# A change to a kernel

A Trainium2 kernel in Tile. Each change is traced through the code before it is run; then its result is given, and at the end why.

## The inputs

From the reference program:

~~~python
D_MODEL = 1024
BATCH = 1
SEQ = 1024
DEPTH = 1
DEC_BATCH = 1
DEC_SEQ = 32
PAST_LEN = 512
CHUNK = 64
WINDOW = 128
N_HEADS = 8
N_KV_HEADS = 2
HEAD_DIM = 64
ATT_W = N_HEADS * HEAD_DIM
KV_W = N_KV_HEADS * HEAD_DIM
CONV_W = 512
CONV_K = 3
X_HEADS = 4
X_HEAD_DIM = 128
X_W = X_HEADS * X_HEAD_DIM
N_MEM = 256
N_BRANCH = 3
EPS = 1e-6
SPLIT_SIZES = (ATT_W, KV_W, KV_W, ATT_W, CONV_W, CONV_W, CONV_W, CONV_W, X_W, X_W, N_BRANCH * D_MODEL)
IN_W = sum(SPLIT_SIZES)
SPLIT_POINTS = tuple(int(p) for p in np.cumsum(SPLIT_SIZES)[:-1])
kernel_name = 'hybrid_swa_sink_shortconv_memxattn_stream_step'
_drawn_inputs = setup_inputs
def setup_inputs(seed: int = 0) -> dict:
    key = jax.random.key(seed)
    ks = jax.random.split(key, 24)
    f32 = jnp.float32
    win = min(WINDOW, PAST_LEN)
    nrm = lambda k, shape, s: (jax.random.normal(k, shape, f32) * s).astype(f32)
    return {
        'x_prompt': nrm(ks[0], (BATCH, SEQ, D_MODEL), 1.0),
        'x_sample': nrm(ks[1], (DEC_BATCH, DEC_SEQ, D_MODEL), 1.0),
        'cache_attn_k': nrm(ks[2], (DEPTH, DEC_BATCH, win, N_KV_HEADS, HEAD_DIM), 1.0),
        'cache_attn_v': nrm(ks[3], (DEPTH, DEC_BATCH, win, N_KV_HEADS, HEAD_DIM), 1.0),
        'cache_conv': nrm(ks[4], (DEPTH, DEC_BATCH, CONV_K - 1, CONV_W), 1.0),
        'cache_mem_k': nrm(ks[5], (DEPTH, DEC_BATCH, N_MEM, X_HEADS, X_HEAD_DIM), 1.0),
        'cache_mem_v': nrm(ks[6], (DEPTH, DEC_BATCH, N_MEM, X_HEADS, X_HEAD_DIM), 1.0),
        'mem_prompt': nrm(ks[7], (BATCH, N_MEM, D_MODEL), 1.0),
        'norm_g': 1.0 + nrm(ks[8], (DEPTH, D_MODEL), 0.02),
        'w_in': nrm(ks[9], (DEPTH, D_MODEL, IN_W), D_MODEL ** -0.5),
        'attn_sink': nrm(ks[10], (DEPTH, N_HEADS), 0.5),
        'w_pa': nrm(ks[11], (DEPTH, ATT_W, D_MODEL), ATT_W ** -0.5),
        'conv_w': nrm(ks[12], (DEPTH, CONV_K, CONV_W), CONV_K ** -0.5),
        'conv_b': nrm(ks[13], (DEPTH, CONV_W), 0.01),
        'w_pb': nrm(ks[14], (DEPTH, CONV_W, D_MODEL), CONV_W ** -0.5),
        'mem_norm_g': 1.0 + nrm(ks[15], (DEPTH, D_MODEL), 0.02),
        'w_mk': nrm(ks[16], (DEPTH, D_MODEL, X_W), D_MODEL ** -0.5),
        'w_mv': nrm(ks[17], (DEPTH, D_MODEL, X_W), D_MODEL ** -0.5),
        'w_px': nrm(ks[18], (DEPTH, X_W, D_MODEL), X_W ** -0.5),
        'w_out': nrm(ks[19], (DEPTH, D_MODEL, D_MODEL), D_MODEL ** -0.5),
        'final_g': 1.0 + nrm(ks[20], (D_MODEL,), 0.02),
    }
def setup_inputs(seed=0):
    import zlib
    import numpy as np
    out = dict(_drawn_inputs(seed))
    spreads = {}
    factors = {'attn_sink': 8.0,
     'conv_b': 8.0,
     'mem_norm_g': 8.174,
     'final_g': 8.72,
     'cache_attn_k': 2.996}
    for name, (base, spread) in spreads.items():
        noise = np.random.default_rng([zlib.crc32(name.encode()), seed]).standard_normal(out[name].shape)
        drawn = base * np.exp(spread * noise) if base else spread * noise
        out[name] = __import__('jax').numpy.asarray(drawn.astype(out[name].dtype))
    for name, factor in factors.items():
        out[name] = (out[name] * factor).astype(out[name].dtype)
    return out
~~~

## The kernel

This version passes the check below. Parts that the changes do not touch are left out, as marked.

~~~python
import numpy as np
import concourse.bass as bass
import concourse.tile as tile
from concourse import mybir
F32 = mybir.dt.float32
F32R = mybir.dt.float32r
AF = mybir.ActivationFunctionType
ALU = mybir.AluOpType
AX = mybir.AxisListType
PSUM = bass.MemoryType.PSUM
DRAM = bass.MemoryType.DRAM
D = 1024
NP = 1024
NS = 32
NT = NP + NS
H = 264
# ... lines 17 to 21 left out
T_K, T_V, T_Q, T_GA, T_XQ, T_GX = 0, 1, 2, 6, 10, 14
T_CC, T_HH, T_BB, T_GB, T_MG = 18, 22, 26, 30, 34
C_G, C_MG, C_HALF, C_ONE, C_NSL, C_FG, C_IDENT, C_W = 0, 8, 16, 17, 18, 20, 28, 156
B11, T2, B21, T1, T3, B22, T4 = range(7)
def stream_kernel(tc, A, O):
# ... lines 27 to 29 left out
    with ExitStack() as ctx:
        sb = ctx.enter_context(tc.tile_pool(name="sb", bufs=1))
# ... lines 32 to 35 left out
        def move(out, in_):
            out, in_ = (x.bitcast(F32) if x.dtype == F32R else x for x in (out, in_))
            sp.dma_start(out=out, in_=in_)
# ... lines 39 to 45 left out
        AOd, BOd, XOd = (dram(nm, [2, 4, 128, NT], F32R) for nm in ("AOd", "BOd", "XOd"))
        def half(tag, name, dt=F32, bufs=2, shape=(128, 528)):
            return sb.tile(list(shape), dt, name=name, tag=tag, bufs=bufs)
        def s2_tile(name, shape=(128, 528), dt=F32):
            return half("s2", name, dt, 3, shape)
        turns = [0]
        def bank2(name, i=None):
            if i is None:
                i = turns[0] = 1 - turns[0]
            return pp.tile([128, 2, 512], F32, name=name, tag=f"P{i}")
        def bank(name, shape=(128, 512)):
            return pq.tile(list(shape), F32, name=name, tag="Q")
        def xslot(i, name, dt=F32, n=NT):
            return sb.tile([128, n], dt, name=name, tag=f"X{i}")
# ... lines 60 to 70 left out
        def sub_lo(eng, lo, x, hi):
            eng.tensor_tensor(out=lo, in0=x, in1=hi.bitcast(F32), op=ALU.subtract)
        def mm3(out, lh, ll, rh, rl, first, last, free=False):
            pe.matmul(out, lh, rh, start=first, stop=False, skip_group_check=free)
            pe.matmul(out, lh, rl, start=False, stop=False, skip_group_check=free)
            pe.matmul(out, ll, rh, start=False, stop=last, skip_group_check=free)
        def raw_load(src, name, width=512):
            r = sb.tile([128, width], F32, name=name, tag="raw", bufs=5)
            move(out=r, in_=src)
            return r
        lon = [0]
        def w_pair(src, name, eng=None):
            n = src.shape[1]
            hi = sb.tile([128, n], F32R, name=f"wh{name}", tag="whi", bufs=4)
            lo = sb.tile([128, n], F32R, name=f"wl{name}", tag="wlo", bufs=4)
            act.copy(hi, src)
# ... lines 87 to 100 stand in the diff
                a11, a21, a22, a12 = self.raws
                if j == 0:
                    src = a11
                elif j == 1:
                    self.s1 = self.comb(1, a21, a22, ALU.add)
                    src = self.s2 = self.comb(2, self.s1, a11, ALU.subtract)
                elif j == 2:
                    src = a12
                elif j == 3:
                    src = self.s1
                elif j == 4:
                    src = self.comb(3, a11, a21, ALU.subtract)
# ... lines 113 to 117 left out
        jobs, made, at = [], [], [0]
# ... lines 119 to 128 left out
        XA = [[[None, None] for _ in range(7)] for _ in range(2)]
        def quad(t, s, cs):
            if len(cs) == 2:
                return t[:, s * 528:(s + 1) * 528].rearrange("p (c h) -> p c h", c=2)
            return t[:, s * H:(s + 1) * H]
        def pv(ps, cs):
            return ps[:, :, :H] if len(cs) == 2 else ps[:, 0, :H]
        def flat(t, cs):
            return t[:, 0:528].rearrange("p (c h) -> p c h", c=2) if len(cs) == 2 else t[:, 0:H]
        def product(ps, cs, j, w, first, last):
            for i, c in enumerate(cs):
                for k in range(4):
                    kc = slice(k * 128, (k + 1) * 128)
# ... lines 142 to 148 stand in the diff
            turns[0] = one_
            def acc(nm_, i):
# ... lines 151 to 185 stand in the diff
            return lambda i: sb.tile([128, NT], F32, name=f"o{nm}_{i}", tag="O", bufs=4)
        def in_pieces(fa, fb):
            return [A["w_in"][x] for x in (2 * fa, 2 * fb, 2 * fb + 1, 2 * fa + 1)]
        c0, c1, both = (0,), (1,), (0, 1)
        def tanh_half(out, x):
# ... lines 191 to 199 stand in the diff
            act.activation(hi, x, AF.Copy, scale=scale)
            dve.scalar_tensor_tensor(out=lo, in0=x, scalar=scale, in1=hi.bitcast(F32), op0=ALU.mult, op1=ALU.subtract)
            move(out=dst(0), in_=hi)
            move(out=dst(1), in_=lo)
        def q_group(nm, t, dst, scale):
            def done(i, o):
                for s in range(2):
                    sl = slice(s * 528, (s + 1) * 528)
                    split_out(lambda l: dst[t + i, l][:, sl], o[:, sl], scale, f"{nm}{i}{s}", 528)
            return group(nm, both, o_tile(nm), act.copy, done)
        def gate_group(nm, t, dst):
            def done(i, o):
                for s in range(2):
                    x = o[:, s * 528:(s + 1) * 528]
                    g = s2_tile(f"g{nm}{i}{s}")
                    tanh_half(g, x)
                    one_plus(x, g, x)
                move(out=dst[t + i], in_=o)
            return group(nm, both, o_tile(nm), act.copy, done)
        CV = {}
# ... lines 220 to 239 left out
        def conv_out_group(f):
            def done(i, o):
                acc = CV["acc"]
                if i == 0:
                    pool.tensor_tensor(out=acc, in0=acc, in1=o, op=ALU.mult)
                    return
                for s in range(2):
                    sl = slice(s * 528, (s + 1) * 528)
                    g = s2_tile(f"gb{f}{s}")
# ... lines 249 to 255 stand in the diff
                x = o[:, 528:] if i == 0 else o
# ... lines 257 to 264 stand in the diff
                        split_out(lambda l: Kd[l][:, s * 528:(s + 1) * 528], o[:, s * 528:(s + 1) * 528], 1.0,
                                  f"{nm}{s}", 528)
                    return
                move(out=O["attn_v"], in_=o[:, 896:1056])
                for j in range(3):
                    tiles = [4 * j + i for i in range(4)] if j < 2 else [8]
                    n, m = (128, 4) if j < 2 else (NS, 1)
                    ps = bank(f"vt{j}").rearrange("p (a b) -> p a b", a=4)
                    for i, tt in enumerate(tiles):
                        pe.transpose(ps[:n, i, :], o[:, tt * 128:tt * 128 + n], ident)
                    hi = half("pth", f"vh{j}", F32R)[:, :512].rearrange("p (a b) -> p a b", a=4)
                    lo = half("ptl", f"vl{j}", F32R)[:, :512].rearrange("p (a b) -> p a b", a=4)
                    act.copy(hi[:n, :m], ps[:n, :m])
# ... lines 278 to 284 stand in the diff
                for i, a in enumerate(parts):
                    pe.matmul(ps[:w, 2 * j:2 * j + 2], a[:, j * w:(j + 1) * w], one.broadcast_to([128, 2]),
                              start=i == 0, stop=i == len(parts) - 1)
            va = sm.tile([128, 6], F32, name=f"va{nm}", tag="va")
            pv_ = ps[:w, :2 * cols].rearrange("p (j t) -> p j t", t=2)
            dve.tensor_scalar(out=va[:w, :cols].unsqueeze(2), in0=pv_[:, :, 0:1], scalar1=1.0 / D, scalar2=EPS,
                              op0=ALU.mult, op1=ALU.add)
# ... lines 292 to 296 left out
        def r_chunk(parts, nm):
            rs = column_rstd(parts, 6, 88, nm)
            ps = bank2(f"rp{nm}")
            for j in range(6):
                spread(ps[:, j // 3, (j % 3) * 88:(j % 3 + 1) * 88], rs, j, 88)
            r = half("u2", f"R{nm}")
            act.copy(r.rearrange("p (s h) -> p s h", s=2), ps[:, :, :H])
            return r
        def slot(c, j, l):
            return 14 * c + 2 * j + l
        XR = {}
        def x_load(c, tags):
            XR[c] = []
            for kp in range(4):
                t = xslot(tags[kp], f"xr{c}_{kp}")
                move(out=t, in_=A["xT"][c, kp])
                XR[c].append(t)
# ... lines 314 to 378 stand in the diff
            move(out=t, in_=A["memT"][:, i * 512:(i + 1) * 512])
            MT.append(t)
        def mem_scale(i):
            s = s2_tile(f"msq{i}")[:, :512]
            act.activation(s, MT[i], AF.Square)
            if i == 0:
                MS["acc"] = s
            else:
                pool.tensor_tensor(out=MS["acc"], in0=MS["acc"], in1=s, op=ALU.add)
# ... lines 388 to 391 left out
        def mt(k):
            return MT[k // 2][:, (k % 2) * 256:(k % 2 + 1) * 256]
        def mv_step(k, w):
            if k == 0:
                for m in range(2):
                    mps[m] = bank2(f"mvp{m}")[:, 0]
# ... lines 398 to 404 stand in the diff
            MS["rs"] = rs = column_rstd([MS["acc"][:, :256], MS["acc"][:, 256:]], 2, 128, "m")
# ... lines 406 to 422 stand in the diff
        def mk_step(f):
            w = wmk[2 * f:2 * f + 2]
            ps = bank(f"mkp{f}")[:, :256]
            for k in range(8):
                cs = slice((k % 4) * 128, (k % 4 + 1) * 128)
                pe.matmul(ps, w[k // 4][:, cs], mt(k), start=k == 0, stop=k == 7)
# ... lines 429 to 438 stand in the diff
            for j in range(cols):
                act.activation(s2v[:n, j, :w], src[:n, j, :w], AF.Exp, bias=nmx[:n, j:j + 1], scale=scale,
                               accum_out=den[:n, j:j + 1])
        def normalise(s2v, n, w, cols, rd):
            pool.tensor_tensor(out=s2v[:n, :cols, :w], in0=s2v[:n, :cols, :w],
                               in1=rd[:n, :cols].unsqueeze(2).broadcast_to([n, cols, w]), op=ALU.mult)
        def split_pt(ps, nm, n, p=128):
# ... lines 446 to 473 left out
        KV, QT = {}, {}
        class Window:
            def __init__(self, b, t):
                self.b, self.t, self.nm = b, t, f"w{b}_{t}"
# ... lines 478 to 518 left out
            def out(self):
                b, t = self.b, self.t
                vw = KV[b][1]
                _, ga, ao = QT[b, t // 2]
                o = bank(f"o{self.nm}")[:, :256]
                for a in range(self.m):
                    c = slice(a * 256, (a + 1) * 256)
                    mm3(o, vw[:, a, 0], vw[:, a, 1], self.p[0][:, c], self.p[1][:, c], a == 0, a == self.m - 1)
                for kv in range(2):
# ... lines 528 to 534 stand in the diff
                        move(out=AOd[l, t - 1:t + 1, :, q].rearrange("t p n -> p t n"), in_=ao[:, l])
        class WindowSample:
            def load(self):
                ts = slice(NP, NT)
                self.q = half("qh", "qs", F32R)[:, :256].rearrange("p (l t n) -> p l t n", l=2, t=4)
                for l in range(2):
# ... lines 541 to 578 left out
            def out(self):
                h, l = self.p
                o = bank("os")
                mm3(o[:, :256], self.v[:, 0, 0], self.v[:, 0, 1], h[:, :256], l[:, :256], True, False)
                mm3(o[:, :256], self.v[:NS, 1, 0], self.v[:NS, 1, 1], h[:NS, 256:512], l[:NS, 256:512], False, True)
                for kv in range(2):
# ... lines 585 to 591 stand in the diff
        class Cross:
            def __init__(self, h, u):
                self.h, self.u, self.nm = h, u, f"x{h}_{u}"
            def load(self):
                h, u = self.h, self.u
                self.ts = ts = slice(u * 256, (u + 1) * 256)
# ... lines 598 to 616 left out
            def turn(self):
                ps = bank(f"pt{self.nm}")
                for m in range(2):
                    for i in range(2):
                        c = (2 * m + i) * 128
                        pe.transpose(ps[:, c:c + 128], self.s2[:, i, m * 128:(m + 1) * 128], ident)
                self.p = split_pt(ps, self.nm, slice(0, 512))
            def out(self):
                mv = MKV[self.h][1]
                o = bank(f"o{self.nm}")[:, :256]
                for m in range(2):
# ... lines 628 to 634 stand in the diff
                self.g, self.nm = g, f"xs{g}"
            def load(self):
                g, ts = self.g, slice(NP, NT)
                hs = slice(2 * g, 2 * g + 2)
                self.q = half("qh", f"q{self.nm}", F32R)[:, :128].rearrange("p (l h n) -> p l h n", l=2, h=2)
                for l in range(2):
# ... lines 641 to 645 left out
                for nm, src in (("k", A["cmk"][:, g * 512:(g + 1) * 512]), ("v", A["cmv"][g])):
                    st = s2_tile(f"st{nm}{self.nm}")[:, :512]
# ... lines 648 to 661 left out
            def turn(self):
                ps = bank(f"pt{self.nm}")
# ... lines 664 to 668 left out
            def out(self):
                o = bank(f"o{self.nm}")[:, :64].rearrange("p (h n) -> p h n", h=2)
                for m in range(2):
                    for a, b in ((0, 0), (0, 1), (1, 0)):
                        for h in range(2):
                            cs = slice((m * 2 + h) * NS, (m * 2 + h + 1) * NS)
                            hs = slice(m * 256 + h * 128, m * 256 + (h + 1) * 128)
# ... lines 676 to 693 stand in the diff
            add(f"ga{t}", T_GA + t, T_GA + t + 1, gate_group(f"ga{t}", t, GAd))
        n_first = len(G)
        for t in (0, 2):
            add(f"xq{t}", T_XQ + t, T_XQ + t + 1, q_group(f"x{t}", t, XQd, 1.0))
        for t in (0, 2):
            add(f"gx{t}", T_GX + t, T_GX + t + 1, gate_group(f"gx{t}", t, GXd))
        for f in range(4):
            add(f"ch{f}", T_CC + f, T_HH + f, conv_in_group(f))
            add(f"bg{f}", T_BB + f, T_GB + f, conv_out_group(f))
# ... lines 703 to 728 stand in the diff
        move(out=sk, in_=A["sinks"])
        move(out=cw, in_=A["convc"])
        nsk = sb.tile([128, 10], F32, name="nsk")
        pool.tensor_scalar(out=nsk, in0=sk, scalar1=-1.0, scalar2=None, op0=ALU.mult)
        for nm, x in (("sk", sk), ("nsk", nsk)):
            C[nm + "p"] = x[:, 0:8].rearrange("p (t k) -> p t k", t=4)
# ... lines 735 to 742 left out
        steps = [st for g in G[n_first:] for st in g]
        end = events[-1][0] + 1
        for i, st in enumerate(steps):
            st()
            while events and events[0][0] * (len(steps) - 4) <= i * end:
                _, k, what = events.pop(0)
                getattr(units[k], what)()
        assert not events
        XSL = {"a": [0, 1, 2, 3, 14, 15, 16, 17], "z": [4, 5, 6, 7, 18, 19, 20, 21],
               "x": [8, 9, 10, 11, 22, 23, 24, 25], "t": [12, 13, 26, 27]}
        def branch(nm, src, slots):
            t = [[xslot(slots[4 * l + k], f"{nm}{l}{k}", F32R) for k in range(4)] for l in range(2)]
            if src is not None:
                for k in range(4):
# ... lines 757 to 763 stand in the diff
                if n not in yraw:
                    br, f = yseq[n]
                    yraw[n] = raw_load(A["w_p"][8 * br + f], f"rp{br}_{f}")
            for n in range(i, min(i + 3, 24)):
                if n not in ypair:
                    ypair[n] = w_pair(yraw[n], f"p{n}")
# ... lines 770 to 775 left out
        def y_tile(i, bt, last=False):
            br, f = yseq[i]
            wh, wl = y_pair(i)
            sg = sb.tile([128, NT], F32, name=f"s{br}_{f}", tag="O", bufs=4)
            move(out=sg, in_=MGd[8 * br + f])
            for c in range(2):
                ps = bank2(f"y{br}_{f}_{c}")
                for s in range(2):
                    ts = slice(s * 528 + c * H, s * 528 + (c + 1) * H)
                    for k in range(4):
                        kc = slice(k * 128, (k + 1) * 128)
# ... lines 787 to 812 stand in the diff
            for l in range(2):
                nm = f"zo{c}_{j}_{l}"
                if home == "O":
                    t = sb.tile([128, NT], F32R, name=nm, tag="O", bufs=4)
                elif isinstance(home[l], str):
                    out.append([half(home[l], f"{nm}{i}", F32R) for i in range(2)])
                    continue
                else:
                    t = xslot(home[l], nm, F32R)
# ... lines 822 to 833 stand in the diff
        def z_first(c, p):
            z0, z1 = z_pair(c, p)
            z_put(c, B11, p, z0)
            dve.tensor_tensor(out=z0, in0=z1, in1=z0, op=ALU.subtract)
            z_put(c, T1, p, z0)
        def z_second(c, p):
            (z0, z1), (w0, w1) = z_pair(c, p), z_pair(c, 2 + p)
# ... lines 841 to 904 stand in the diff
    return w.reshape(k, 128, n, 128).transpose(2, 1, 0, 3)
def _halves(w):
    return _tiles(w).reshape(-1, 128, 2, 512).transpose(0, 2, 1, 3).reshape(-1, 128, 512)
def _w_in(w_in, heads):
    q, k, v, ga, bb, cc, hh, gb, xq, gx, mg = np.split(
        w_in, [512, 640, 768, 1280, 1792, 2304, 2816, 3328, 3840, 4352], axis=1)
# ... lines 911 to 914 left out
    for kv in range(2):
# ... lines 916 to 926 left out
    lo = 64 * (i // 64)
# ... lines 928 to 949 left out
    cb = x["conv_b"][0].reshape(1, 4, 128).transpose(2, 1, 0)
# ... lines 951 to 953 left out
_OUTS = {"yT": (2, 8, 128, 528), "attn_k": (128, 160), "attn_v": (128, 160), "conv": (128, 4, 4),
# ... lines 955 to 960 left out
    A = {n: nc.dram_tensor(f"in_{n}", v.shape, mybir.dt.from_np(v.dtype), kind="ExternalInput").ap()
         for n, v in arrays.items()}
    O = {n: nc.dram_tensor(f"out_{n}", s, F32, kind="ExternalOutput").ap() for n, s in _OUTS.items()}
# ... lines 964 to 976 left out
~~~

## The check

Each version is built for the chip and then run in the instruction-level simulator with its race detector on. The run must end, and the outputs must be finite and agree with the reference within bounds. A version can fail by a data race, a semaphore race, a deadlock, NaN or inf, wrong values, a read of memory that it has not written, or a refusal by the build. The simulator fills memory that was never written with NaN and refuses most reads of bytes that still belong to an earlier tile. Tile gives a tile its slot at its first write; tiles of one tag take their slots in the order in which the code first writes them, while other ready work may be reordered; a deadlock over slots is found when the kernel is built. The race detector takes semaphore waits and drains, with what follows from them, as order. Queue order serves between TensorE's matmuls and transposes, except in the row-tile case below; on another engine it does not order a compute instruction's write after an earlier compute instruction's read, whatever the distance. It also counts as data races, when nothing orders them, two engines on one PSUM bank and 32-partition quadrant, reads included; two matmuls from different row tiles of one tiling mode into one bank and quadrant; and two Pool instructions in which different Q7 cores both read or both write the same 16 partitions, the cores being counted from each operand's start partition. A wait on an engine's compute instruction covers its earlier compute instructions. Most reads of SBUF or PSUM bytes last written under another tensor's name are refused, padding included.

## Change 1, to the kernel above

~~~diff
--- before.py
+++ after.py
@@ -87,14 +87,14 @@
             sub_lo(eng or pool, lo, src, hi)
             return hi, lo
         class Weights:
-            def __init__(self, nm, pieces, engs=None):
-                self.nm, self.pieces, self.raws, self.engs = nm, pieces, None, engs or [None] * 7
+            def __init__(self, nm, pieces, comb=None, engs=None):
+                self.nm, self.pieces, self.raws, self.eng, self.engs = nm, pieces, None, comb or pool, engs or [pool] * 7
             def load(self):
                 if self.raws is None:
                     self.raws = [raw_load(p, f"r{self.nm}_{i}") for i, p in enumerate(self.pieces)]
             def comb(self, i, a, b, op):
                 s = sb.tile([128, 512], F32, name=f"S{i}_{self.nm}", tag="S", bufs=3)
-                dve.tensor_tensor(out=s, in0=a, in1=b, op=op)
+                self.eng.tensor_tensor(out=s, in0=a, in1=b, op=op)
                 return s
             def make(self, j):
                 self.load()
@@ -142,7 +142,7 @@
                     mm3(ps[:, i, :H], w[0][:, kc], w[1][:, kc], XA[c][j][0][k], XA[c][j][1][k],
                         first and k == 0, last and k == 3, True)
         gn = [0]
-        def group(nm, cs, out_tile, c11, done):
+        def group(nm, cs, out_tile, c11, done, add=False):
             st = {}
             gn[0] += 1
             one_ = gn[0] % 2
@@ -151,35 +151,45 @@
                 if len(cs) == 1 and nm_ in ("pa", "pc"):
                     return bank(f"{nm_}{nm}", (128, 1, 512))
                 return bank2(f"{nm_}{nm}", i)
+            def total(tile, s, ps, first):
+                q = quad(st[tile], s, cs)
+                dve.tensor_tensor(out=q, in0=pv(ps, cs), in1=flat(st["u2"], cs) if first and not add else q, op=ALU.add)
             def s0():
                 st["a"], st["b"] = out_tile(0), out_tile(1)
                 st["pa"] = acc("pa", one_)
                 product(st["pa"], cs, B11, pair(), True, True)
-                act.copy(quad(st["a"], 0, cs), pv(st["pa"], cs))
+                st["u2"] = half("u2", f"u2{nm}")
+                act.copy(flat(st["u2"], cs), pv(st["pa"], cs))
             def s1():
                 p = acc("pb", 1 - one_)
                 product(p, cs, T2, pair(), True, True)
-                st["u2"] = half("u2", f"u2{nm}")
-                dve.tensor_tensor(out=flat(st["u2"], cs), in0=pv(p, cs), in1=quad(st["a"], 0, cs), op=ALU.add)
+                u = flat(st["u2"], cs)
+                dve.tensor_tensor(out=u, in0=pv(p, cs), in1=u, op=ALU.add)
+                if add:
+                    for tile, s in (("b", 1), ("a", 1), ("b", 0)):
+                        q = quad(st[tile], s, cs)
+                        pool.tensor_tensor(out=q, in0=q, in1=u, op=ALU.add)
             def s2():
                 product(st["pa"], cs, B21, pair(), False, True)
-                c11(quad(st["a"], 0, cs), pv(st["pa"], cs))
+                if add:
+                    total("a", 0, st["pa"], False)
+                else:
+                    c11(quad(st["a"], 0, cs), pv(st["pa"], cs))
             def s3():
                 st["pc"] = acc("pc", 1 - one_)
                 product(st["pc"], cs, T1, pair(), True, True)
-                dve.tensor_tensor(out=quad(st["b"], 1, cs), in0=pv(st["pc"], cs), in1=flat(st["u2"], cs), op=ALU.add)
+                total("b", 1, st["pc"], True)
             def s4():
                 st["pd"] = acc("pd", one_)
                 product(st["pd"], cs, T3, pair(), True, True)
-                q = quad(st["b"], 1, cs)
-                dve.tensor_tensor(out=q, in0=pv(st["pd"], cs), in1=q, op=ALU.add)
+                total("b", 1, st["pd"], False)
             def s5():
                 product(st["pc"], cs, B22, pair(), False, True)
-                dve.tensor_tensor(out=quad(st["a"], 1, cs), in0=pv(st["pc"], cs), in1=flat(st["u2"], cs), op=ALU.add)
+                total("a", 1, st["pc"], True)
                 done(0, st["a"])
             def s6():
                 product(st["pd"], cs, T4, pair(), False, True)
-                dve.tensor_tensor(out=quad(st["b"], 0, cs), in0=pv(st["pd"], cs), in1=flat(st["u2"], cs), op=ALU.add)
+                total("b", 0, st["pd"], True)
                 done(1, st["b"])
             return [s0, s1, s2, s3, s4, s5, s6]
         def o_tile(nm):
@@ -191,9 +201,9 @@
             act.activation(out, x, AF.Tanh, scale=0.5)
         def one_plus(out, t, x):
             dve.scalar_tensor_tensor(out=out, in0=t, scalar=1.0, in1=x, op0=ALU.add, op1=ALU.mult)
-        def half_split(hi, lo, x):
-            act.activation(hi, x, AF.Copy, scale=0.5)
-            dve.scalar_tensor_tensor(out=lo, in0=x, scalar=0.5, in1=hi.bitcast(F32), op0=ALU.mult, op1=ALU.subtract)
+        def quarter_split(hi, lo, x):
+            act.activation(hi, x, AF.Copy, scale=0.25)
+            dve.scalar_tensor_tensor(out=lo, in0=x, scalar=0.25, in1=hi.bitcast(F32), op0=ALU.mult, op1=ALU.subtract)
         def split_out(dst, x, scale, nm, n):
             hi = half("pth", f"eh{nm}", F32R)[:, :n]
             lo = half("ptl", f"el{nm}", F32R)[:, :n]
@@ -249,7 +259,7 @@
                     tanh_half(g, o[:, sl])
                     one_plus(g, g, o[:, sl])
                     pool.tensor_tensor(out=g, in0=g, in1=acc[:, sl], op=ALU.mult)
-                    split_out(lambda l: BOd[l, f][:, sl], g, 0.5, f"cb{f}{s}", 528)
+                    split_out(lambda l: BOd[l, f][:, sl], g, 0.25, f"cb{f}{s}", 528)
             return group(f"bg{f}", both, o_tile(f"bg{f}"), act.copy, done)
         def mg_group(nm, t):
             def done(i, o):
@@ -257,8 +267,27 @@
                 tanh_half(x, x)
                 move(out=MGd[t + i], in_=o)
             return group(nm, both, o_tile(nm), tanh_half, done)
-        def kv_group(nm):
-            def done(i, o):
+        def kv_group(nm, f2):
+            w = [w_pair(raw_load(A["w_in"][2 * f + h], f"rkv{f}{h}"), f"kv{f}{h}", dve) for f in f2 for h in range(2)]
+            o = [o_tile(nm)(i) for i in range(2)]
+            for c in range(2):
+                for i in range(2):
+                    ps = bank2(f"pd{nm}{c}{i}")
+                    for s in range(2):
+                        for kh in range(2):
+                            hi, lo = w[2 * i + kh]
+                            for k in range(4):
+                                kc = slice(k * 128, (k + 1) * 128)
+                                xh, xl = (x[k] for x in XD[c, kh, s])
+                                mm3(ps[:, s, :H], hi[:, kc], lo[:, kc], xh, xl, kh + k == 0, kh == 1 and k == 3)
+                    act.copy(o[i].rearrange("p (s c h) -> p s c h", s=2, c=2)[:, :, c], ps[:, :, :H])
+                if c == 0:
+                    yield
+            for i in range(2):
+                kv_done(nm, i, o[i])
+            yield
+        def kv_done(nm, i, o):
+            if True:
                 if i == 0:
                     move(out=O["attn_k"], in_=o[:, 896:1056])
                     for s in range(2):
@@ -278,7 +307,6 @@
                     sub_lo(dve, lo[:n, :m], ps[:n, :m], hi[:n, :m])
                     for l, x in enumerate((hi, lo)):
                         move(out=Vd[tiles[0]:tiles[0] + m, :n, l].rearrange("a p d -> p a d"), in_=x[:n, :m])
-            return group(nm, both, o_tile(nm), act.copy, done)
         def column_rstd(parts, cols, w, nm):
             ps = bank(f"cs{nm}")
             for j in range(cols):
@@ -314,65 +342,61 @@
         def xk(c, k):
             return XR[c][k // 2][:, (k % 2) * 528:(k % 2 + 1) * 528]
         def x_stats(c):
-            acc = []
-            for e, ks in ((pool, range(5, 8)), (dve, range(5))) if c else ((dve, range(8)),):
-                tot = None
-                for k in ks:
-                    s = half("pth" if e is dve else "ptl", f"sq{c}_{k}")
-                    act.activation(s, xk(c, k), AF.Square)
-                    if tot is None:
-                        tot = s
-                    else:
-                        e.tensor_tensor(out=tot, in0=tot, in1=s, op=ALU.add)
-                acc.append(tot)
-            return r_chunk(acc, f"x{c}")
+            tot = None
+            for k in range(8):
+                s = half("gt", f"sq{c}_{k}", F32, 3)
+                act.activation(s, xk(c, k), AF.Square)
+                if tot is None:
+                    tot = s
+                else:
+                    dve.tensor_tensor(out=tot, in0=tot, in1=s, op=ALU.add)
+            return r_chunk([tot], f"x{c}")
         def x_norm(c, R):
             for k in range(8):
                 dve.scalar_tensor_tensor(out=xk(c, k), in0=xk(c, k), scalar=cst[:, C_G + k:C_G + k + 1], in1=R,
                                          op0=ALU.mult, op1=ALU.mult)
         def xb(c, kh, s, kk):
             return XR[c][2 * kh + kk].rearrange("p (k s h) -> p k s h", k=2, s=2)[:, :, s]
-        def operand(c, j):
-            hi = xslot(slot(c, j, 0), f"xh{c}_{j}", F32R)
-            lo = xslot(slot(c, j, 1), f"xl{c}_{j}", F32R)
-            XA[c][j] = [[t[:, k * H:(k + 1) * H] for k in range(4)] for t in (hi, lo)]
+        def operand(c, j, tiles=None):
+            hi, lo = tiles or [xslot(slot(c, j, l), f"x{'hl'[l]}{c}_{j}", F32R) for l in range(2)]
+            if tiles is None:
+                XA[c][j] = [[t[:, k * H:(k + 1) * H] for k in range(4)] for t in (hi, lo)]
             return hi, lo
-        def x_combine(c):
-            n = [0]
-            def put(op, kk, src):
-                hi, lo = (t[:, kk * 528:(kk + 1) * 528].rearrange("p (k h) -> p k h", k=2) for t in op)
-                act.copy(hi, src)
-                sub_lo((dve, pool, dve, pool, pool)[n[0] % 5], lo, src, hi)
-                n[0] += 1
+        XD = {}
+        def put(op, kk, src):
+            hi, lo = (t[:, kk * 528:(kk + 1) * 528].rearrange("p (k h) -> p k h", k=2) for t in op)
+            act.copy(hi, src)
+            sub_lo(dve, lo, src, hi)
+        def x_blocks(c, b12):
+            ops = {}
+            for kh, s, j in ((0, 0, B11), (0, 1, None), (1, 0, B21), (1, 1, B22)):
+                ops[kh, s] = op = operand(c, j, b12 if j is None else None)
+                XD[c, kh, s] = [[t[:, k * H:(k + 1) * H] for k in range(4)] for t in op]
+            for kh in range(2):
+                for kk in range(2):
+                    for s in range(2):
+                        put(ops[kh, s], kk, xb(c, kh, s, kk))
+        def x_sums(c):
             def comb(out, a, b):
                 dve.tensor_tensor(out=out, in0=a, in1=b, op=ALU.subtract)
-            b11, t2, t1 = operand(c, B11), operand(c, T2), operand(c, T1)
-            t1s = []
-            tt = [sb.tile([128, NT], F32, name=f"t{i + 1}{c}", tag="O", bufs=4).rearrange("p (k h) -> p k h", k=4)
-                  for i in range(2)]
+            def pieces(tag):
+                return [half(tag, f"{tag}t{c}{kk}").rearrange("p (k h) -> p k h", k=2) for kk in range(2)]
+            u, v = pieces("pth"), pieces("ptl")
+            t1, t2 = operand(c, T1), operand(c, T2)
             for kk in range(2):
-                put(b11, kk, xb(c, 0, 0, kk))
+                comb(u[kk], xb(c, 0, 1, kk), xb(c, 0, 0, kk))
+                comb(v[kk], xb(c, 1, 1, kk), u[kk])
+                put(t2, kk, v[kk])
             for kk in range(2):
-                t, u = (x[:, 2 * kk:2 * kk + 2] for x in tt)
-                comb(t, xb(c, 0, 1, kk), xb(c, 0, 0, kk))
-                comb(u, xb(c, 1, 1, kk), t)
-                put(t2, kk, u)
-                put(t1, kk, t)
-                t1s.append(u)
-                if kk == 0:
-                    b21 = operand(c, B21)
-                put(b21, kk, xb(c, 1, 0, kk))
-                comb(u, xb(c, 1, 0, kk), u)
+                put(t1, kk, u[kk])
                 comb(xb(c, 0, 1, kk), xb(c, 1, 1, kk), xb(c, 0, 1, kk))
+                comb(u[kk], xb(c, 1, 0, kk), v[kk])
             t3 = operand(c, T3)
             for kk in range(2):
                 put(t3, kk, xb(c, 0, 1, kk))
-            b22 = operand(c, B22)
-            for kk in range(2):
-                put(b22, kk, xb(c, 1, 1, kk))
             t4 = operand(c, T4)
             for kk in range(2):
-                put(t4, kk, t1s[kk])
+                put(t4, kk, u[kk])
         MT, MS, mps = [], {}, {}
         def mem_load(i):
             t = half(("qh", "kw", "vw", "ao")[i], f"memt{i}")[:, :512]
@@ -398,7 +422,7 @@
             for m in range(2):
                 pe.matmul(mps[m], mt(k)[:, m * 128:(m + 1) * 128], w, start=k == 0, stop=k == 7)
         def mem_w(src, name, tag, bufs):
-            t = sb.tile([128, 512], F32, name=name, tag=tag, bufs=bufs)
+            t = sb.tile([128, 528 if tag in ("qh", "kw", "vw", "ao") else 512], F32, name=name, tag=tag, bufs=bufs)[:, :512]
             move(out=t, in_=src)
             return t
         def mem_rstd():
@@ -406,17 +430,17 @@
             ps = bank("rpm")
             for m in range(2):
                 spread(ps[:, m * 128:(m + 1) * 128], rs, m, 128)
-            MS["rm"] = rm = half("gt", "rm", F32, 3)[:, :256]
+            MS["rm"] = rm = s2_tile("rm")[:, :256]
             act.copy(rm, ps[:, :256])
         def mv_out():
             for m in range(2):
                 mo = s2_tile(f"mvo{m}")[:, :512]
                 act.activation(mo, mps[m], AF.Copy, scale=MS["rs"][:, m:m + 1])
                 move(out=O["mem_v"][m], in_=mo)
-                hi = half("pth", f"mvh{m}", F32R)[:, :512]
-                lo = half("ptl", f"mvl{m}", F32R)[:, :512]
+                hi = half("gt", f"mvh{m}", F32R, 3)[:, :512]
+                lo = half("gt", f"mvl{m}", F32R, 3)[:, :512]
                 act.copy(hi, mo)
-                sub_lo(pool, lo, mo, hi)
+                sub_lo(dve, lo, mo, hi)
                 for l, x in enumerate((hi, lo)):
                     move(out=MVd[:, :, m, l].rearrange("h p d -> p h d"),
                          in_=x.rearrange("p (h d) -> p h d", h=4))
@@ -429,10 +453,10 @@
             mo = s2_tile(f"mko{f}")[:, :256]
             dve.tensor_tensor(out=mo, in0=ps, in1=MS["rm"], op=ALU.mult)
             move(out=O["mem_k"][f], in_=mo)
-            hi = half("pth", f"mkh{f}", F32R)[:, :256]
-            lo = half("ptl", f"mkl{f}", F32R)[:, :256]
+            hi = half("gt", f"mkh{f}", F32R, 3)[:, :256]
+            lo = half("gt", f"mkl{f}", F32R, 3)[:, :256]
             act.copy(hi, mo)
-            sub_lo(pool, lo, mo, hi)
+            sub_lo(dve, lo, mo, hi)
             for l, x in enumerate((hi, lo)):
                 move(out=MKd[f, :, l], in_=x)
         def softmax(s2v, src, n, w, cols, nmx, scale, den):
@@ -528,7 +552,7 @@
                     r = slice(kv * 64, (kv + 1) * 64)
                     ov = o[r, kv * 128:(kv + 1) * 128]
                     dve.tensor_tensor(out=ov, in0=ov, in1=ga[r, t % 2], op=ALU.mult)
-                    half_split(ao[r, 0, t % 2], ao[r, 1, t % 2], ov)
+                    quarter_split(ao[r, 0, t % 2], ao[r, 1, t % 2], ov)
                 if t % 2:
                     q = slice(b * 128, (b + 1) * 128)
                     for l in range(2):
@@ -585,7 +609,7 @@
                     r = slice(kv * 64, (kv + 1) * 64)
                     ov = o[r, kv * 128:(kv + 1) * 128].rearrange("p (t q) -> p t q", t=4)
                     dve.tensor_tensor(out=ov, in0=ov, in1=self.ga[r], op=ALU.mult)
-                    half_split(self.ao[r, 0], self.ao[r, 1], ov)
+                    quarter_split(self.ao[r, 0], self.ao[r, 1], ov)
                 for x in range(2):
                     move(out=AOd[x, :, :, NP:NT].rearrange("t p n -> p t n"), in_=self.ao[:, x])
         MKV = {}
@@ -628,7 +652,7 @@
                     c = slice(m * 256, (m + 1) * 256)
                     mm3(o, mv[:, m, 0], mv[:, m, 1], self.p[0][:, c], self.p[1][:, c], m == 0, m == 1)
                 dve.tensor_tensor(out=o, in0=o, in1=self.g, op=ALU.mult)
-                half_split(self.ao[:, 0], self.ao[:, 1], o)
+                quarter_split(self.ao[:, 0], self.ao[:, 1], o)
                 move(out=XOd[:, self.h, :, self.ts].rearrange("l p n -> p l n"), in_=self.ao)
         class CrossSample:
             def __init__(self, g):
@@ -676,18 +700,17 @@
                             pe.matmul(o[:, h], self.mv[a][:, hs], self.p[b][:, cs],
                                       start=(m == 0 and a + b == 0 and h == 0), stop=(m == 1 and a == 1 and h == 1))
                 dve.tensor_tensor(out=o, in0=o, in1=self.gx, op=ALU.mult)
-                half_split(self.ao[:, 0], self.ao[:, 1], o)
+                quarter_split(self.ao[:, 0], self.ao[:, 1], o)
                 for l in range(2):
                     move(out=XOd[l, 2 * self.g:2 * self.g + 2, :, NP:NT].rearrange("h p n -> p h n"),
                                  in_=self.ao[:, l])
         G = []
-        def add(nm, fa, fb, steps, engs=None):
-            w = Weights(nm, in_pieces(fa, fb), engs)
+        def add(nm, fa, fb, steps):
+            w = Weights(nm, in_pieces(fa, fb))
             jobs.extend((w, j) for j in range(7))
             G.append(steps)
         cw = sb.tile([128, 4, 6], F32, name="cw")
         nco = sb.tile([128, 4, 4], F32, name="nco")
-        add("kv", T_K, T_V, kv_group("kv"))
         for t in (0, 2):
             add(f"q{t}", T_Q + t, T_Q + t + 1, q_group(f"q{t}", t, Qd, 0.125))
         for t in (0, 2):
@@ -703,26 +726,32 @@
         for t in range(0, 24, 2):
             add(f"mg{t}", T_MG + t, T_MG + t + 1, mg_group(f"mg{t}", t))
         move(out=cst, in_=A["consts"])
-        x_load(0, [slot(1, j, l) for j in (B21, T3) for l in range(2)])
+        x_load(0, [slot(1, j, l) for j in (T1, T2) for l in range(2)])
         for i in range(4):
             mem_load(i)
         wmv = [mem_w(A["w_mv"][k], f"rmv{k}", ("whi", "wlo")[k // 4], 4) for k in range(8)]
-        x_load(1, [slot(1, j, l) for j in (B22, T4) for l in range(2)])
-        wmk = [mem_w(A["w_mk"][k], f"rmk{k}", *(("raw", 5) if k < 5 else ("S", 3))) for k in range(8)]
+        x_load(1, [slot(1, j, l) for j in (T4, T3) for l in range(2)])
         R0 = x_stats(0)
         for i in range(4):
             mem_scale(i)
-        R1 = x_stats(1)
         x_norm(0, R0)
         for k in range(8):
             mv_step(k, wmv[k])
+        wmk = [mem_w(A["w_mk"][k], f"rmk{k}", *(("S", 3), ("qh", 2), ("kw", 2), ("vw", 2), ("ao", 2), ("raw", 5))[max(k - 2, 0)])
+               for k in range(8)]
         mem_rstd()
-        x_combine(0)
+        x_blocks(0, [xslot(slot(0, T4, l), f"b12{l}", F32R) for l in range(2)])
+        R1 = x_stats(1)
+        kv = kv_group("kv", (T_K, T_V))
         mv_out()
         x_norm(1, R1)
         for f in range(4):
             mk_step(f)
-        x_combine(1)
+        next(kv)
+        x_blocks(1, [sb.tile([128, NT], F32R, name=f"b12c1{l}", tag="O", bufs=4) for l in range(2)])
+        next(kv)
+        x_sums(0)
+        x_sums(1)
         C["dist"] = sb.tile([128, 256], F32, name="dist")
         move(out=C["dist"], in_=A["dists"][:, :256])
         sk = sb.tile([128, 10], F32, name="sk")
@@ -757,7 +786,7 @@
                     for l in range(2):
                         move(out=t[l][k], in_=src[l, k])
             return t
-        yseq = [(br, f) for br in (0, 2, 1) for f in range(8)]
+        yseq = [(br, f + 4 * h) for h, o in enumerate(((0, 2, 1), (1, 2, 0))) for br in o for f in range(4)]
         yraw, ypair = {}, {}
         def y_pair(i):
             for n in range(i, min(i + 5, 24)):
@@ -787,26 +816,18 @@
                         mm3(ps[:, s, :H], wh[:, kc], wl[:, kc], bt[0][k][:, ts], bt[1][k][:, ts], k == 0, k == 3)
                 sv = sg.rearrange("p (s c h) -> p s c h", s=2, c=2)[:, :, c]
                 zv = z_tile(c, f)
-                one_plus(zv if br == 0 else sv, sv, ps[:, :, :H])
-                if br:
+                first = i % 12 < 4
+                one_plus(zv if first else sv, sv, ps[:, :, :H])
+                if not first:
                     (dve if last else pool).tensor_tensor(out=zv, in0=zv, in1=sv, op=ALU.add)
-        ba = branch("a", AOd, XSL["a"])
-        for i in range(8):
-            if i == 2:
-                bx = branch("x", XOd, XSL["x"])
-            y_tile(i, ba)
-        bb_ = branch("b", BOd, XSL["a"])
-        for i in range(8):
-            y_tile(8 + i, bx)
-        move(out=O["conv"], in_=nco)
-        for cs in (c0, c1):
-            for f in range(0, 8, 2):
-                w = Weights(f"wo{f}c{cs[0]}", [A["w_out"][x] for x in (2 * f, 2 * f + 2, 2 * f + 3, 2 * f + 1)],
-                            [pool, dve, pool, pool, dve, pool, pool])
-                jobs.extend((w, j) for j in range(7))
         xs_, ts_, as_ = XSL["x"], XSL["t"], XSL["a"]
-        homes = {(0, B11): xs_[0:2], (0, T1): xs_[2:4], (0, T2): xs_[4:6], (0, T3): xs_[6:8], (0, B21): ts_[0:2],
-                 (0, B22): ts_[2:4], (0, T4): ("qh", "kw"), (1, B11): ("vw", "ao"), (1, T1): ("pth", "ptl"),
+        outs = ((c0, 0), (c1, 0), (both, 2), (both, 4), (c0, 6), (c1, 6))
+        for cs, f in outs:
+            w = Weights(f"wo{f}c{cs[0]}", [A["w_out"][x] for x in (2 * f, 2 * f + 2, 2 * f + 3, 2 * f + 1)], dve,
+                        [pool] * 7 if len(cs) == 2 else [pool, dve, pool, pool, dve, pool, pool])
+            jobs.extend((w, j) for j in range(7))
+        homes = {(0, B11): ts_[0:2], (0, T1): ts_[2:4], (0, T2): xs_[0:2], (0, T3): xs_[2:4], (0, B21): xs_[4:6],
+                 (0, B22): xs_[6:8], (0, T4): ("qh", "kw"), (1, B11): ("vw", "ao"), (1, T1): ("pth", "ptl"),
                  (1, T2): as_[0:2], (1, B21): as_[2:4], (1, T3): as_[4:6], (1, B22): as_[6:8], (1, T4): "O"}
         def z_operand(c, j):
             out, home = [], homes[c, j]
@@ -822,12 +843,11 @@
                 out.append([t[:, 0:528], t[:, 528:1056]])
             ZO[c, j] = [[v.rearrange("p (k h) -> p k h", k=2) for v in o] for o in out]
             XA[c][j] = [[o[k // 2][:, (k % 2) * H:(k % 2 + 1) * H] for k in range(4)] for o in out]
-        ZO, zn = {}, [0]
+        ZO = {}
         def z_put(c, j, p, src):
             hi, lo = ZO[c, j][0][p], ZO[c, j][1][p]
             act.copy(hi, src)
-            zn[0] += 1
-            sub_lo((dve, pool)[zn[0] % 2], lo, src, hi)
+            sub_lo(dve, lo, src, hi)
         def z_pair(c, p):
             v = ZS[c, p].rearrange("p (f s h) -> p f s h", f=2, s=2)
             return v[:, :, 0], v[:, :, 1]
@@ -841,64 +861,86 @@
             dve.tensor_tensor(out=z0, in0=w1, in1=z0, op=ALU.subtract)
             z_put(c, T2, p, z0)
             z_put(c, B21, p, w0)
-            pool.tensor_tensor(out=z1, in0=w1, in1=z1, op=ALU.subtract)
+            dve.tensor_tensor(out=z1, in0=w1, in1=z1, op=ALU.subtract)
             z_put(c, T3, p, z1)
             z_put(c, B22, p, w1)
             dve.tensor_tensor(out=w0, in0=w0, in1=z0, op=ALU.subtract)
             z_put(c, T4, p, w0)
-        for c in range(2):
-            z_operand(c, B11)
-            z_operand(c, T1)
-        for j in (T2, B21, T3, B22, T4):
-            z_operand(0, j)
-        for i in range(8):
-            y_tile(16 + i, bb_, i > 3)
-            if i in (2, 4):
+        br = {0: branch("a", AOd, as_)}
+        for i in range(24):
+            b, f = yseq[i]
+            if i == 2:
+                br[2] = branch("x", XOd, xs_)
+            if i == 8:
+                br[1] = branch("b", BOd, as_)
+            if i == 16:
+                br[0] = branch("aa", AOd, as_)
+            if i == 20:
+                for j in (T2, B21, T3, B22, T4):
+                    z_operand(0, j)
+            y_tile(i, br[b], i >= 20)
+            if i == 12:
                 for c in range(2):
-                    z_first(c, i // 2 - 1)
-            if i == 6:
+                    z_operand(c, B11)
+                    z_operand(c, T1)
+            if i in (12, 14):
+                for c in range(2):
+                    z_first(c, (i - 12) // 2)
+            if i == 22:
                 z_second(0, 0)
         z_second(0, 1)
         for j in (T2, B21, T3, B22, T4):
             z_operand(1, j)
-        for i in range(2):
-            z_second(1, i)
-        RT = {}
-        def out_group(c, f):
+        for p in range(2):
+            z_second(1, p)
+        RT, SQ = {}, {}
+        def result(c, g):
+            t, i = RT[c, g]
+            if i is None:
+                return t.rearrange("p (s c h) -> p s c h", s=2, c=2)[:, :, c]
+            return t[:, i * 528:(i + 1) * 528].rearrange("p (s h) -> p s h", s=2)
+        def out_group(cs, f):
+            nm = f"wo{cs[0]}{f}"
+            for i in range(2):
+                if len(cs) == 2:
+                    t = xslot(XSL["z"][4 * i + f // 2], f"res{f}_{i}")
+                    for c in cs:
+                        RT[c, f + i] = t, None
+                else:
+                    if i == 0:
+                        t = xslot(XSL["z"][4 * cs[0] + f // 2], f"res{cs[0]}_{f}")
+                    RT[cs[0], f + i] = t, i
+                for c in cs:
+                    move(out=result(c, f + i), in_=A["xT"][c, f // 2][:, i * 528:(i + 1) * 528].rearrange(
+                        "p (s h) -> p s h", s=2))
             def tile_(i):
-                if i == 0:
-                    RT[c, f] = xslot(XSL["z"][4 * c + f // 2], f"res{c}_{f}")
-                return RT[c, f][:, i * 528:(i + 1) * 528]
+                t, k = RT[cs[0], f + i]
+                return t if k is None else t[:, k * 528:(k + 1) * 528]
             def done(i, r):
-                g = f + i
-                x = half("gt", f"xres{c}_{g}", F32, 3)
-                move(out=x, in_=A["xT"][c, g // 2][:, (g % 2) * 528:(g % 2 + 1) * 528])
-                dve.scalar_tensor_tensor(out=r, in0=r, scalar=0.5, in1=x, op0=ALU.mult, op1=ALU.add)
-                s = s2_tile(f"rsq{c}_{g}")
-                act.activation(s, r, AF.Square)
-                if g:
-                    pool.tensor_tensor(out=s, in0=s, in1=RT[c, "acc"], op=ALU.add)
-                RT[c, "acc"] = s
-            return group(f"wo{c}_{f}", (c,), tile_, act.copy, done)
+                for c in cs:
+                    s = s2_tile(f"rsq{c}_{f + i}")
+                    act.activation(s.rearrange("p (s h) -> p s h", s=2), result(c, f + i), AF.Square)
+                    if c in SQ:
+                        dve.tensor_tensor(out=s, in0=s, in1=SQ[c], op=ALU.add)
+                    SQ[c] = s
+            return group(nm, cs, tile_, None, done, True)
         def finish(c):
-            R = r_chunk([RT[c, "acc"]], f"o{c}")
+            R = r_chunk([SQ[c]], f"o{c}").rearrange("p (s h) -> p s h", s=2)
             for g in range(8):
-                r = RT[c, g // 2 * 2][:, (g % 2) * 528:(g % 2 + 1) * 528]
+                r = result(c, g)
                 fg = cst[:, C_FG + g:C_FG + g + 1]
                 if g % 3 == 2:
                     act.activation(r, r, AF.Copy, scale=fg)
                     pool.tensor_tensor(out=r, in0=r, in1=R, op=ALU.mult)
                 else:
                     dve.scalar_tensor_tensor(out=r, in0=r, scalar=fg, in1=R, op0=ALU.mult, op1=ALU.mult)
-                move(out=O["yT"][c, g], in_=r)
-        for f in range(0, 8, 2):
-            for st in out_group(0, f):
+                move(out=O["yT"][c, g].rearrange("p (s h) -> p s h", s=2), in_=r)
+        for i, (cs, f) in enumerate(outs):
+            for st in out_group(cs, f):
                 st()
-        for f in range(0, 8, 2):
-            for st in out_group(1, f):
-                st()
-            if f == 0:
-                finish(0)
+            if i == 4:
+                pass
+        finish(0)
         finish(1)
 def _tiles(w):
     k, n = w.shape[0] // 128, w.shape[1] // 128
~~~

### Trace

1. Hunks in order.
- `Weights`: comb engine becomes Pool by default, tag S.
- `group`: new `add` mode and `total`; `u2` is allocated in s0.
- `quarter_split` and scale 0.25 replace 0.5.
- `kv_group` becomes a generator of direct products: tags raw, whi, wlo, O, P.
- `x_stats` moves to tag gt; `x_combine` becomes `x_blocks` plus `x_sums`: X slots, pth, ptl, O.
- `mem_w` tags, `rm` in s2, memory splits in gt.
- The prologue is reordered.
- y order is halved, and branch a is loaded twice.
- `move(out=O["conv"], in_=nco)` is in a removed block.
- `homes` is permuted; the z subtractions go to DVE.
- `out_group` preloads the residual; `finish` uses strided views.

2. Does the group algebra still hold? s0 copies the B11 product into u2, and s1 makes u2 = B11 + T2. s3 and s4 give b1 = u + T1 + T3. s5 gives a1 = u + (T1 + B22). s6 gives b0 = u + (T3 + T4). These are the old sums. With `add`, s1 adds u to b1, a1 and b0 once, `first and not add` is false, so every total is psum + q. a0 gets only pa (B11 + B21) plus the residual. Each quadrant receives u exactly once.

3. Engine legality there: Pool takes `q` and `u`, both SBUF. `total` is DVE with one PSUM input and one SBUF input. Nothing on Pool touches PSUM.

4. Scale: previously the branch was halved and `scalar=0.5` was applied in `done`. Now the branch is 0.25 and the factor in `done` is gone. The paths through `quarter_split` and the conv `split_out` all changed, so a, b and x agree.

5. kv generator: the call runs nothing. The first `next` makes 4 raws, 4 pairs, 2 O tiles and c=0, then yields. The second does c=1, `kv_done` and yields again, so no StopIteration. Weight 2f+h pairs with `XD[c, kh, s]`, K half h, matching `in_pieces` (2fa is a11, 2fa+1 is a12). Flag `kh + k == 0` starts once per bank and `kh == 1 and k == 3` stops it. raw holds wmk7 + 4 = 5 of 5.

6. X slots, with slot = 14c + 2j + l. XR0 sits in 20, 21, 16, 17; XR1 in 26, 27, 22, 23. `x_blocks(0)` takes 0, 1, b12 in 12, 13, then 4, 5 and 10, 11, none of them occupied. `x_blocks(1)` takes 14, 15, 18, 19, 24, 25 and two O buffers beside the two of kv, 4 of 4. `x_sums(0)` takes 6, 7, 2, 3, 8, 9, then 12, 13, whose b12 was last read by kv c=0. `x_sums(1)` reuses 20, 21, 16, 17 after XR0's last read. Its T3 goes to 22, 23, after XR1's kh=1 tiles were last read by `comb(u[kk], xb(c, 1, 0, kk), v[kk])`. T4 goes to 26, 27 after the `put` of T3. No cycle appears.

7. Sums: u = B12 − B11, v = B22 − u, T3 = B22 − B12, T4 = B21 − v. The deleted `x_combine` computed the same.

8. Could the reordered prologue deadlock over P? `turns` gives rpx0 P1, mvp0 P0, mvp1 P1, rpx1 P0. rpx1 is written in code before `mv_out` reads mps[0]. Its slot waits for the mvo0 activation, which needs only mps[0], `MS["rs"]` and an s2 slot. None of those depends on R1. The activation is ready work that may be scheduled ahead, so the chain opens. The pool's buffer count is not printed; even one buffer leaves no cycle. The s2 order is msq, rm, mvo0, mvo1 in three slots, which drains.

9. Tag gt: `tot` holds one of three and each square another. mvh and mvl follow after `tot` is consumed by `column_rstd`. wmk: k=0..2 in S, 3..6 as second buffers of qh, kw, vw, ao beside memt, 7 in raw. The width of 528 matches `half`.

10. y order: i=0..3 br0, 4..7 br2, 8..11 br1 with f 0..3; then 12..15 br1, 16..19 br2, 20..23 br0 with f 4..7. `first = i % 12 < 4` fires for 0..3 and 12..15, so every z tile is initialised before it is added to. Branch b loads into as_ at i=8, after a's last use at 3. aa loads at 16, after b's last use at 15. x slots are taken for z operands at i=20, after use 19. `z_first` at 12 and 14 needs f 0..3, complete at 11. `z_second(0, 0)` at 22 needs f 4, 5, done at 20 and 21. These close by index.

11. Output tiles: c0 f0 z[0], c1 f0 z[4], both f2 z[1], z[5], f4 z[2], z[6], c0 f6 z[3], c1 f6 z[7]. All are distinct. The preload views `(s c h)` agree with `quad` and with `result`. Every byte read by `total` is loaded by `move(out=result(c, f + i), ...)` first. Squares: SQ[0], SQ[1] and one new tile fill s2's three slots, and the old one frees after each add. `finish` covers g 0..7 for both c, so yT is complete.

12. Remaining outputs. attn_k and attn_v are still written in `kv_done`, mem_v in `mv_out`, mem_k in `mk_step`. For conv, `_OUTS` still declares `"conv": (128, 4, 4)`. The passing code wrote it by `move(out=O["conv"], in_=nco)` between the y loops. That line is deleted. Is it put back? The added `move` lines have as targets the Vd-side code unchanged, `result(c, f + i)` and `O["yT"]`. The new y loop goes from `br = {0: ...}` to the z operands with no mention of `nco`, and the output loop ends in `if i == 4: pass`. `nco` is still allocated as `nco = sb.tile([128, 4, 4], ...)`, but no printed line sends it out. The hidden lines are unchanged by the diff, and a second conv store among them would have been redundant in the passing version.

13. So out_conv is ExternalOutput memory with no writer. The simulator fills unwritten memory with NaN, and the finite check reads all 128 × 4 × 4 values. No engine reads those bytes, so no read refusal precedes the check.

14. Weighing. Slots, PSUM order, algebra and scales appear sound; the closest call was rpx1 waiting on mps[0], opened by the independent mvo0 activation. The missing conv store is certain on every schedule and shows only at the output comparison. The forecast is a build and run that complete, with NaN in the conv output.

Verdict before the run: it produces NaN or inf (chance of passing: 5 in 100).

### Result

The version produced NaN or inf.

~~~text
output 0 (1, 1024, 1024): relative error 2.529e-06 (under 2e-2 is asked for); farthest at (0, 857, 418): -11.702842712402344 for -11.70261287689209
output 1 (1, 32, 1024): relative error 7.439e-07 (under 2e-2 is asked for); farthest at (0, 4, 384): 7.123075485229492 for 7.123109817504883
output 2 (1, 1, 128, 2, 64): relative error 4.337e-07 (under 2e-2 is asked for); farthest at (0, 0, 103, 0, 5): 3.135097026824951 for 3.135099411010742
output 3 (1, 1, 128, 2, 64): relative error 4.366e-07 (under 2e-2 is asked for); farthest at (0, 0, 30, 0, 21): 1.3977471590042114 for 1.397750735282898
output 4 (1, 1, 2, 512): relative error nan (under 2e-2 is asked for); farthest at (0, 0, 0, 0): nan for 0.8490929007530212; 1024 of 1024 elements are not finite
output 5 (1, 1, 256, 4, 128): relative error 4.333e-07 (under 2e-2 is asked for); farthest at (0, 0, 51, 2, 50): -11.69290542602539 for -11.692937850952148
output 6 (1, 1, 256, 4, 128): relative error 4.344e-07 (under 2e-2 is asked for); farthest at (0, 0, 222, 1, 54): -13.947230339050293 for -13.947254180908203
output 7 (1, 1, 32, 2, 64): relative error 4.285e-07 (under 2e-2 is asked for); farthest at (0, 0, 17, 0, 9): -0.8625932335853577 for -0.862595796585083
output 8 (1, 1, 32, 2, 64): relative error 4.314e-07 (under 2e-2 is asked for); farthest at (0, 0, 1, 0, 43): -2.702165126800537 for -2.702162742614746
output 9 (1, 1, 2, 512): relative error nan (under 2e-2 is asked for); farthest at (0, 0, 0, 0): nan for 0.10041993856430054; 1024 of 1024 elements are not finite
~~~

## Trying a fix

Steps 12 and 13 found it: outputs 4 and 9, both (1, 1, 2, 512) and wholly non-finite, together are the 2048 values of `"conv": (128, 4, 4)`. The repair must store `nco` once, after the convolution groups; the new y loop is nearest the deleted place.

~~~diff
--- before.py
+++ after.py
@@ -874,4 +874,5 @@
             if i == 8:
                 br[1] = branch("b", BOd, as_)
+                move(out=O["conv"], in_=nco)
             if i == 16:
                 br[0] = branch("aa", AOd, as_)
~~~

The store runs once, at `i == 8`, after every step in `G` has been traced, so Tile makes it wait for the writers of `nco`. It takes no new slot, and `nco` keeps the allocation it already had. The other eight outputs were finite and within bounds. The remaining risk is a wrong value in `nco` that the NaN hid, but the diff leaves its printed allocation alone, so a pass is very likely. Chance of passing: 96 in 100.

The patched version passed the check.

The patched version passed, which bears out the missing store as the only fault the check found; it was not run on a chip. The patch cures it: `O["conv"]` has a writer again and no part of the change is given up. That the writers of `nco` precede `i == 8` rests partly on left-out lines.

## Why change 1 failed

The rule comes from the code and the check's statement: an `ExternalOutput` tensor holds a result only if some instruction stores it. Before the change, one `move` between the y loops did this for the convolution state, although the loops had no part in it. On a chip the code would likewise send nothing to this output, so its contents would not be the result (not run).

The trace in hindsight. The forecast before the run was right, by the right cause. Step 12 decided it, by following the deleted store and searching the added code for another; step 13 gave the correct symptom.

One phrase in step 12 is false: "The added `move` lines have as targets the Vd-side code unchanged". The added `move` lines have two targets only, `result(c, f + i)` and `O["yT"]`; the Vd store is an unchanged line. The last sentence of step 2, "Each quadrant receives u exactly once", is also false: b1, a1 and b0 receive u once each, while a0 receives none, as the sentence before it says and as the algebra requires.

Step 12 rested on left-out lines for the absence of a second conv store, and step 8, for which the buffer count is not printed, argued from the worst case of one buffer. The all-NaN conv outputs settle the first. The completed runs settle that no slot deadlock arose, and the agreement of the other outputs supports steps 4, 7 and 10, and the sums of step 2, in the simulator.

To carry over. When a change deletes or rewrites a block, list every store to an external output among the deleted lines and check that the new code still writes what each one wrote, even when the store has nothing to do with the block's purpose.
